# A change to a kernel

A Trainium2 kernel in raw Bass. Each change is traced through the code before it is run; then its result is given, and at the end why.

## The inputs

From the reference program:

~~~python
D_MODEL = 1024
BATCH = 1
SEQ = 512
DEPTH = 1
GRID_W = 64
CTX_LEN = 256
HEAD_DIM = 64
BRANCH_W = 256
N_BRANCH = 4
A_HQ = 4
A_HKV = 2
C_HQ = 4
C_HKV = 2
WINDOW = 128
Q_BLOCK = 128
F_GROUPS = 4
F_GROUP_W = 64
G_HEADS = 4
G_DK = 64
G_DV = 64
G_CHUNK = 32
N_EXPERTS = 16
N_GROUPS = 4
EXPERTS_PER_GROUP = N_EXPERTS // N_GROUPS
TOP_K = 2
D_EXPERT = 256
ROPE_THETA = 10000.0
EPS = 1e-6
MOD_CHUNKS = 6
IN_WIDTHS = (
    A_HQ * HEAD_DIM, A_HKV * HEAD_DIM, A_HKV * HEAD_DIM,
    F_GROUPS * F_GROUP_W,
    C_HQ * HEAD_DIM, C_HKV * HEAD_DIM, C_HKV * HEAD_DIM,
    G_HEADS * G_DK, G_HEADS * G_DK, G_HEADS * G_DK,
    G_HEADS * G_DV, G_HEADS * G_DV,
    N_BRANCH * D_MODEL,
)
IN_SPLITS = tuple(int(v) for v in np.cumsum(IN_WIDTHS)[:-1])
IN_COLS = int(sum(IN_WIDTHS))
kernel_name = 'hybrid_gated_branch_dit_trunk'
_drawn_inputs = setup_inputs
def setup_inputs(seed: int = 0) -> dict:
    key = jax.random.key(seed)
    ks = jax.random.split(key, 24)
    f32 = jnp.float32
    def nrm(k, shape, fan_in, gain=1.0):
        return jax.random.normal(k, shape, f32) * (gain * fan_in ** -0.5)
    def gain_vec(k, shape):
        return 1.0 + 0.05 * jax.random.normal(k, shape, f32)
    return {
        'x': jax.random.normal(ks[0], (BATCH, SEQ, D_MODEL), f32),
        'c': jax.random.normal(ks[1], (BATCH, D_MODEL), f32),
        'ctx': jax.random.normal(ks[2], (BATCH, CTX_LEN, D_MODEL), f32),
        'c_ctx': jax.random.normal(ks[3], (D_MODEL,), f32),
        'mod_w': nrm(ks[4], (DEPTH, D_MODEL, MOD_CHUNKS * D_MODEL), D_MODEL, 0.5),
        'mod_b': 0.01 * jax.random.normal(ks[5], (DEPTH, MOD_CHUNKS * D_MODEL), f32),
        'norm1_g': gain_vec(ks[6], (DEPTH, D_MODEL)),
        'norm2_g': gain_vec(ks[7], (DEPTH, D_MODEL)),
        'w_in': nrm(ks[8], (DEPTH, D_MODEL, IN_COLS), D_MODEL),
        'qnorm_a': gain_vec(ks[9], (DEPTH, HEAD_DIM)),
        'knorm_a': gain_vec(ks[10], (DEPTH, HEAD_DIM)),
        'qnorm_c': gain_vec(ks[11], (DEPTH, HEAD_DIM)),
        'knorm_c': gain_vec(ks[12], (DEPTH, HEAD_DIM)),
        'sink_c': 0.5 * jax.random.normal(ks[13], (DEPTH, C_HQ), f32),
        'hgrn_lb_logits': 0.5 * jax.random.normal(ks[14], (2, DEPTH, G_HEADS * G_DK), f32),
        'hgrn_onorm_g': gain_vec(ks[15], (DEPTH, G_DV)),
        'w_branch': nrm(ks[16], (DEPTH, N_BRANCH, BRANCH_W, D_MODEL), BRANCH_W),
        'w_out': nrm(ks[17], (DEPTH, D_MODEL, D_MODEL), D_MODEL),
        'router_w': nrm(ks[18], (D_MODEL, N_EXPERTS), D_MODEL),
        'router_b': 0.01 * jax.random.normal(ks[19], (N_EXPERTS,), f32),
        'moe_w1': nrm(ks[20], (DEPTH, N_EXPERTS, D_MODEL, D_EXPERT), D_MODEL),
        'moe_w3': nrm(ks[21], (DEPTH, N_EXPERTS, D_MODEL, D_EXPERT), D_MODEL),
        'moe_w2': nrm(ks[22], (DEPTH, N_EXPERTS, D_EXPERT, D_MODEL), D_EXPERT),
    }
def setup_inputs(seed=0):
    import zlib
    import numpy as np
    out = dict(_drawn_inputs(seed))
    spreads = {}
    factors = {'ctx': 3.568,
     'qnorm_a': 7.944,
     'knorm_a': 8.0,
     'qnorm_c': 7.936,
     'knorm_c': 7.038,
     'sink_c': 8.0,
     'hgrn_onorm_g': 4.815}
    for name, (base, spread) in spreads.items():
        noise = np.random.default_rng([zlib.crc32(name.encode()), seed]).standard_normal(out[name].shape)
        drawn = base * np.exp(spread * noise) if base else spread * noise
        out[name] = jnp.asarray(drawn.astype(out[name].dtype))
    for name, factor in factors.items():
        out[name] = (out[name] * factor).astype(out[name].dtype)
    return out
~~~

## The kernel

This version passes the check below. Parts that the changes do not touch are left out, as marked.

~~~python
from contextlib import ExitStack
import numpy as np
import concourse.bass as bass
from concourse import mybir
ALU = mybir.AluOpType
ACT = mybir.ActivationFunctionType
AX = mybir.AxisListType
F32 = mybir.dt.float32
P = 128
D = 1024
KD = D // P
SEQ, CTX = 512, 256
XT, CT = SEQ // P, CTX // P
NT = XT + CT
HD = 64
# ... lines 16 to 25 left out
CW = 512
RING = 3
GRID_W = 64
TABLE = ["ident", "tri_fw", "tri_bw", "rem_fw", "rem_bw", "win_prev", "win_next", "before", "ones", "iota"]
IND = len(TABLE) * P
LOW = IND + NCH
DFT = LOW + 16
TOK = DFT + 256
# ... lines 34 to 41 stand in the diff
GATE_ORDER = [3, 1, 0, 2]
def proj_groups():
    out = []
    for n, load in enumerate(LOADS):
        if load[0] != "in":
            continue
        c = load[1]
# ... lines 49 to 67 left out
def build(nc, A, out):
    ctx = ExitStack()
    with ctx:
        def sb(name, shape):
            return ctx.enter_context(nc.sbuf_tensor(name, shape, F32))
        def sem(name):
            return ctx.enter_context(nc.semaphore(name))
        tab = sb("tab", [P, TABW])
        rope = sb("rope", [P, XT, 2, 32])
        rows = sb("rows", [P, P])
# ... lines 78 to 83 stand in the diff
        gain4 = sb("gain4", [P, 4, HD])
        gain12 = sb("gain12", [P, 12, HD])
        onorm = sb("onorm", [P, HD])
        sink = sb("sink", [P, 4])
        rbias = sb("rbias", [P, NE])
        rw = sb("rw", [P, KD, NE])
        stat = sb("stat", [P, 64])
        mhalf = sb("mhalf", [P, 12])
# ... lines 92 to 100 left out
        def region(at, *shape):
            n = int(np.prod(shape))
            v = arena[:, at:at + n]
            if len(shape) == 1:
                return v
            names = "abcd"[:len(shape)]
            return v.rearrange(f"p ({' '.join(names)}) -> p {' '.join(names)}", **dict(zip(names, shape)))
        SLOT = (KD + 2) * CW
        R_RING, R_HT, R_HC, R1 = 0, 15360, 19456, 21504
        R_YT, R_QK, R_V, R_G = 27648, 31744, 36352, 37888
        ring = region(R_RING, RING, KD + 2, CW)
        hT = region(R_HT, KD, SEQ)
        hcT = region(R_HC, KD, CTX)
        xin = region(R1, NT, D)
        yT = region(R_YT, NB, 2, SEQ)
        fuT = yT[:, 1]
        qk = region(R_QK, NT, 12, HD)
        v = region(R_V, NT, BW)
        gf = region(R_G, NT, 512)
        kout = gf
# ... lines 121 to 127 stand in the diff
        hf, hlog, hrem, hcum, hncum = (region(R1 + a * 512, 512) for a in range(5))
        hk = region(R1 + 2560, 2, 512)
        egate = region(R1 + 3584, XT, BW)
        lb, omlb = region(R1 + 4608, 512), region(R1 + 5120, 512)
        Vexp = region(R1, 2, 4, NCH, HD)
# ... lines 133 to 138 stand in the diff
        rtmp = region(R_G + 4352, 4, 12, 32)
        qT = region(R_G, 4, SEQ)
        kT = region(R_G + 2048, 2, SEQ + CTX)
        Pr = region(R1, 2, 768)
        PT = region(R1 + 1536, 2, 768)
        yA = region(R1 + 3072, XT, BW)
        yC = region(R1 + 4096, XT, BW)
# ... lines 146 to 157 left out
        hg = region(R_HT, 2, D)
        hgT = region(R_HT + 2048, KD, P)
        PICKS = 4
        pick = region(R_HT + 3072, PICKS * XT * P // 2).bitcast(mybir.dt.bfloat16).rearrange("p (a t n) -> p a t n", a=PICKS, t=XT)
        ys = region(R_YT, 2, D)
        sl = region(R_YT + 2048, 2 * P)
        aT = region(R_YT + 2304, 2, P)
# ... lines 165 to 174 stand in the diff
        ps = ctx.enter_context(nc.psum_tensor("ps", [P, 8, 512], F32))
        def const(name):
            i = TABLE.index(name) * P
            return tab[:, i:i + P]
        ident = const("ident")
        rows_in, table_in, small_in = sem("rows_in"), sem("table_in"), sem("small_in")
        x_in = [sem(f"x_in{t}") for t in range(NT)]
        ring_in = [sem(f"ring_in{i}") for i in range(RING)]
        ring_used = [sem(f"ring_used{i}") for i in range(RING)]
        mrow_mm, mrow_ready, mrowT = sem("mrow_mm"), sem("mrow_ready"), sem("mrowT")
        macc_ready, macc_mm = sem("macc_ready"), sem("macc_mm")
        dft_in, wb_in, xr_in, out_done = sem("dft_in"), sem("wb_in"), sem("xr_in"), sem("out_done")
# ... lines 187 to 193 stand in the diff
        qkinT_done, qinT_ready, kinT_ready, hgrn1_done = sem("qkinT_done"), sem("qinT_ready"), sem("kinT_ready"), sem("hgrn1_done")
        vexp_ready, kv_done, state_step = sem("vexp_ready"), sem("kv_done"), sem("state_step")
        att_done, attm_ready, o_done, o_read, yG_ready = sem("att_done"), sem("attm_ready"), sem("o_done"), sem("o_read"), sem("yG_ready")
        fgc_done, gcs_ready, yF_done, yF_ready = sem("fgc_done"), sem("gcs_ready"), sem("yF_done"), sem("yF_ready")
        qk_norm, rope_done = sem("qk_norm"), sem("rope_done")
        qkT_mm, qkT_ready = sem("qkT_mm"), sem("qkT_ready")
        sc_done, neg_ready, p_ready, pt_mm, pt_act, pt_dve, pv_done, y_norm = (
            sem("sc_done"), sem("neg_ready"), sem("p_ready"), sem("pt_mm"), sem("pt_act"), sem("pt_dve"), sem("pv_done"), sem("y_norm"))
        yT_mm, yT_ready = sem("yT_mm"), sem("yT_ready")
        silu_q = sem("silu_q")
        gate_mm, th_ready, gm_ready, merged_add = sem("gate_mm"), sem("th_ready"), sem("gm_ready"), sem("merged_add")
        mod_ready, mcast_ready, mbc_mm, mbc_ready = sem("mod_ready"), sem("mcast_ready"), sem("mbc_mm"), sem("mbc_ready")
        wo_mm, wo_add, ssq2, xn2_done, x2T_mm, h2T_act, h2T_dve, masks_ready = (
            sem("wo_mm"), sem("wo_add"), sem("ssq2"), sem("xn2_done"), sem("x2T_mm"), sem("h2T_act"), sem("h2T_dve"), sem("masks_ready"))
        rt_mm, rt_exp, gate_ready = sem("rt_mm"), sem("rt_exp"), sem("gate_ready")
        xs_done, pos_mm, route_ready, slot_step = sem("xs_done"), sem("pos_mm"), sem("route_ready"), sem("slot_step")
        pick_ready, pick_mm, tok_ready, tok_step = sem("pick_ready"), sem("pick_mm"), sem("tok_ready"), sem("tok_step")
        hg_in = [sem(f"hg_in{i}") for i in range(2)]
        ys_out = [sem(f"ys_out{i}") for i in range(2)]
        yg_in = [[sem(f"yg_in{t}_{c}") for c in range(2)] for t in range(XT)]
        hg_mm, hgT_act, hgT_dve = sem("hg_mm"), sem("hgT_act"), sem("hgT_dve")
        a_mm, aT_ready, tokb_ready = sem("a_mm"), sem("aT_ready"), sem("tokb_ready")
        h_mm, silu_ready, a_done, y_mm, ys_done = sem("h_mm"), sem("silu_ready"), sem("a_done"), sem("y_mm"), sem("ys_done")
        shift_done = sem("shift_done")
        add_done, gather_go = sem("add_done"), sem("gather_go")
        root_ask, root_done = sem("root_ask"), sem("root_done")
        groups = proj_groups()
# ... lines 221 to 224 left out
        def last_group(chunk):
            return max(g for g, x in enumerate(groups) if x[1] == chunk) + 1
        def ring_value(n):
            return sum(32 if LOADS[m][0] == "gate" else 16 for m in range(n % RING, n + 1, RING))
        def used_value(n):
            return n // RING + 1
# ... lines 231 to 237 stand in the diff
            eng.wait_ge(route_ready, 1)
            n = eng.value_load(extra[0:1, 0:1], min_val=0, max_val=3)
            with eng.If(n > 0):
                with eng.Fori(1, n + 1) as r:
# ... lines 242 to 257 left out
        def _(sp):
            mw = A["mod_w"][0].rearrange("(k p) c -> p k c", p=P)
            wi = A["w_in"][0].rearrange("(k p) c -> p k c", p=P)
            wo = A["w_out"][0].rearrange("(k p) c -> p k c", p=P)
            def load(n):
                if n >= RING:
                    sp.wait_ge(ring_used[n % RING], used_value(n - RING))
                what, c = LOADS[n][0], LOADS[n][1]
                dst, ready = ring[:, n % RING, 0:KD, :], ring_in[n % RING]
                if what == "gate":
                    half = LOADS[n][2]
                    at = GATE0 + c * D + half * CW
                    sp.dma_start(dst, wi[:, :, at:at + CW]).then_inc(ready, 16)
                    sp.dma_start(ring[:, n % RING, KD:KD + 2, :],
                                 A["w_branch"][0, c].rearrange("(k p) n -> p k n", p=P)[:, :, half * CW:(half + 1) * CW]).then_inc(ready, 16)
                else:
                    src = {"mod": mw, "in": wi, "out": wo}[what]
                    sp.dma_start(dst, src[:, :, c * CW:(c + 1) * CW]).then_inc(ready, 16)
            def rowview(a):
                return a.rearrange("(k p) -> k p", p=P)
            sp.dma_start(rows[0:8, :], rowview(A["c"][0])).then_inc(rows_in, 16)
            sp.dma_start(rows[8:16, :], rowview(A["c_ctx"])).then_inc(rows_in, 16)
            sp.dma_start(rows[16:64, :], rowview(A["mod_b"][0])).then_inc(rows_in, 16)
# ... lines 281 to 295 stand in the diff
                sp.dma_start(gain4[:, i], A[name].partition_broadcast(P).rearrange("q a d -> q (a d)")).then_inc(small_in, 16)
            sp.dma_start(onorm[:, :], A["hgrn_onorm_g"].partition_broadcast(P).rearrange("q a d -> q (a d)")).then_inc(small_in, 16)
# ... lines 298 to 310 stand in the diff
            load(second_gate)
            load(second_gate + 1)
            sp.wait_ge(qkT_ready, 7)
            sp.dma_start(xr, A["x"][0].rearrange("(t p) d -> p t d", p=P)).then_inc(xr_in, 16)
            for n in range(second_gate + 2, N_OUT - 2):
                load(n)
            def load_expert(q, e):
                e = bass.ds(e, 1)
                sp.dma_start(w13[q][:, 0], A["moe_w1"][0, e].rearrange("e (k p) f -> p (e k) f", p=P)).then_inc(moe_in[q], 16)
                sp.dma_start(w13[q][:, 1], A["moe_w3"][0, e].rearrange("e (k p) f -> p (e k) f", p=P)).then_inc(moe_in[q], 16)
                for f in range(2):
                    sp.dma_start(w2[q][f], A["moe_w2"][0, e, f * P:(f + 1) * P].rearrange("e p d -> p (e d)")).then_inc(moe_in[q], 16)
# ... lines 323 to 326 left out
            sp.wait_ge(ring_used[(N_OUT - 1) % RING], used_value(N_OUT - 1))
# ... lines 328 to 330 left out
            for t in range(XT):
                if t == XT - 1:
                    for n in range(N_OUT, N_LOADS):
                        sp.wait_ge(ring_used[n % RING], used_value(n))
# ... lines 335 to 357 left out
        def _(pe):
            def mm(o, l, r, start, stop):
                return nc.tensor.matmul(o, l, r, start=start, stop=stop, skip_group_check=True)
            def turn(o, i, n=P):
# ... lines 362 to 408 stand in the diff
                        last = mm(ps[:, bank, 0:hi - lo], hcT[:, k, (t - XT) * P:(t - XT + 1) * P], w[:, lo:hi], k == 0, k == KD - 1)
                    else:
                        last = mm(ps[:, bank, 0:hi - lo], hT[:, k, t * P:(t + 1) * P], w[:, lo:hi], k == 0, k == KD - 1)
                last.then_inc(pj_mm, 1)
                if g + 1 == len(groups) or groups[g + 1][0] != n:
                    pe.wait_ge(pj_mm, g + 1)
                    nc.tensor.sem_inc(ring_used[slot], 1)
# ... lines 416 to 467 left out
            def chunk_out(t):
                if t == 0:
                    pe.wait_ge(state_step, 16 * (NT - 1) + 12)
# ... lines 471 to 473 left out
                for h in range(4):
                    par, pair = h % 2, h // 2
                    r = par * HD
                    bank, at = 2 + par, pair * HD
# ... lines 478 to 480 left out
                    for d in range(2):
                        for j in range(NCH):
                            slot = 4 * t + j + 1 if d == 0 else 16 - (4 * t + j)
# ... lines 484 to 487 left out
            def gate_part(g, part):
                b, half, j, n = gates[g]
                bank, flight = gate_bank(g)
                at = j * P
                if part == 0:
                    pe.wait_ge(ring_in[n % RING], ring_value(n))
# ... lines 494 to 504 left out
                if j == 3:
                    pe.wait_ge(gate_mm, g + 1)
                    nc.tensor.sem_inc(ring_used[n % RING], 1)
            def gate(g):
                gate_part(g, 0)
                gate_part(g, 1)
            def turn_y(j, bank):
                y, ft = (yG, yA, yC)[j // 2], j % 2
# ... lines 513 to 524 stand in the diff
                proj(12 + i)
                turn_qk_in(i)
                if i in (0, 4):
                    mod_sum(1 + i // 4)
            for pos in range(NT):
# ... lines 530 to 541 left out
            pe.wait_ge(pj_done, len(groups))
# ... lines 543 to 570 left out
            pe.wait_ge(qk_norm, NT)
# ... lines 572 to 647 left out
            def w_out(t):
                for half in range(2):
                    n, m = N_OUT + half, 2 * t + half
                    pe.wait_ge(ring_in[n % RING], ring_value(n))
# ... lines 652 to 680 left out
            for n in range(N_OUT, N_LOADS):
                nc.tensor.sem_inc(ring_used[n % RING], 1)
# ... lines 683 to 747 left out
            experts(0)
            extra_rounds(pe, experts)
        @block.scalar
        def _(act):
# ... lines 752 to 769 stand in the diff
                return A_(o, i, ACT.Copy)
# ... lines 771 to 777 stand in the diff
                                B[:, 0:256].rearrange("p (b a e) -> p b a e", b=2, a=2))
                if c == 3:
                    last = A_(gf[:, t, :], B, ACT.Exp, scale=-1.0)
                elif c == 2:
                    if t < XT:
                        copy(gq[:, t], B[:, 256:512])
                        A_(egate[:, t], B[:, 256:512], ACT.Exp, scale=-1.0)
# ... lines 785 to 805 left out
            def log_f(i):
# ... lines 807 to 809 left out
                A_(hlog, hf, ACT.Ln).then_inc(log_ready, 1)
            def exp_sums(i):
# ... lines 812 to 817 left out
                A_(hrem, ps[:, 0, :], ACT.Exp)
                last = A_(edec[:, t].rearrange("p a b -> p (a b)"), ps[:, 2, 0:16], ACT.Exp)
                if t < XT:
                    A_(hcum, ps[:, 1, :], ACT.Exp)
# ... lines 822 to 829 stand in the diff
                    log_f(0)
            for i, t in enumerate(order1):
                exp_sums(i)
                if i + 1 < NT:
# ... lines 834 to 840 left out
            def take_y(j, bank):
                act.wait_ge(yT_mm, j + 1)
                copy(yT[:, (3, 0, 2)[j // 2], j % 2, :], ps[:, bank, :]).then_inc(yT_ready, 1)
            def tanh(g):
# ... lines 845 to 847 left out
                A_(th[:, g % 2, :], ps[:, gate_bank(g)[0], :], ACT.Tanh, scale=0.5).then_inc(th_ready, 1)
# ... lines 849 to 860 left out
            for j in range(7):
                act.wait_ge(qkT_mm, j + 1)
                B = ps[:, 2 + j % 2, :]
# ... lines 864 to 878 left out
            for u, (br, h, t) in enumerate(units):
# ... lines 880 to 892 left out
                A_(Pr[:, u % 2, 0:w], S[:, lo:lo + w], ACT.Exp, bias=stat[:, b3:b3 + 1], scale=SCALE,
                   accum_out=stat[:, b3 + 1:b3 + 2]).then_inc(p_ready, 1)
# ... lines 895 to 905 left out
            def modulate_x2(t):
                act.wait_ge(x2T_mm, t + 1)
                for k in range(KD // 2):
                    last = A_(h2T[:, k, t * P:(t + 1) * P], ps[:, (0, 6)[t % 2], k * P:(k + 1) * P], ACT.Identity,
                              bias=modc[:, 3 * KD + k, 0:1], scale=A2[:, k:k + 1])
                last.then_inc(h2T_act, 1)
            for t in range(XT):
# ... lines 913 to 915 left out
                A_(junk, xr[:, t], ACT.Square, accum_out=stat[:, 32 + t:33 + t]).then_inc(ssq2, 1)
# ... lines 917 to 920 left out
            A_(rt[:, 0:64], ps[:, 4, 0:64], ACT.Exp, scale=-1.0).then_inc(rt_exp, 1)
            def experts(r):
                if not isinstance(r, int):
                    act.wait_ge(add_done, 2 * XT * r)
                def modulate(i, o):
                    act.wait_ge(hg_mm, nth(r, i, o))
                    for k in range(KD // 2):
                        last = A_(hgT[:, k, :], ps[:, 0, k * P:(k + 1) * P], ACT.Identity,
                                  bias=modc[:, 3 * KD + k, 0:1], scale=A2[:, k:k + 1])
# ... lines 930 to 933 left out
                def step(i, o):
                    act.wait_ge(h_mm, nth(r, i, o))
                    A_(sl, ps[:, 2, 0:256], ACT.Silu).then_inc(silu_ready, 1)
# ... lines 937 to 948 left out
        def _(dve):
            V = nc.vector
            steps = [0]
            def link(ins):
                steps[0] += 1
                ins.then_inc(dve_step, 1)
                dve.wait_ge(dve_step, steps[0])
            roots = [0]
            def rsqrt(o, i, inv):
                V.tensor_scalar(o, i, inv, EPS, ALU.mult, ALU.add).then_inc(root_ask, 1)
                roots[0] += 1
                dve.wait_ge(root_done, roots[0])
            dve.wait_ge(rowsT, 1)
            V.tensor_copy(cols[:, :], ps[:, 0, 0:80]).then_inc(cols_ready, 1)
            dve.wait_ge(cols_ready, 1)
# ... lines 964 to 985 stand in the diff
                V.tensor_copy(gain12[:, a:b, :], gain4[:, i:i + 1, :].broadcast_to([P, b - a, HD]))
            dve.wait_ge(lb_exp, 1)
            link(V.reciprocal(lb, omlb))
            link(V.tensor_tensor(omlb, omlb, lb, ALU.mult))
# ... lines 990 to 1012 left out
            V.sem_inc(silu_q, 1)
            for i, t in enumerate(order1):
# ... lines 1015 to 1023 left out
                if t < XT:
                    dve.wait_ge(qkinT_done, t + 1)
                    V.tensor_copy(kinT[t].rearrange("p a b -> p (a b)"), ps[:, 4, :]).then_inc(kinT_ready, 1)
# ... lines 1027 to 1031 left out
            for pos in range(NT):
                dve.wait_ge(kv_done, 2 * pos + 2)
                for c in range(NCH):
# ... lines 1035 to 1037 left out
                    for d in range(2):
                        t = (fw_tiles, bw_tiles)[d][pos]
                        j = c if d == 0 else NCH - 1 - c
                        for pair in range(2):
                            if n >= 4:
                                dve.wait_ge(state_step, n - 3)
                            V.scalar_tensor_tensor(H[:, 2 * d + pair, state_slot(i + 1), :],
                                                   H[:, 2 * d + pair, state_slot(i), :],
                                                   edec[:, t, 2 * d + pair, j:j + 1],
                                                   ps[:, 3 + d, pair * 256 + j * HD:pair * 256 + (j + 1) * HD],
# ... lines 1048 to 1054 stand in the diff
                link(V.tensor_scalar(acc, ring[:, slot, 0, :], cond[:, 0, 0:1], None, ALU.mult))
                for k in range(1, KD):
                    last = V.scalar_tensor_tensor(acc, ring[:, slot, k, :], cond[:, k, 0:1], acc, ALU.mult, ALU.add)
                    if k < KD - 1:
# ... lines 1059 to 1061 left out
                V.sem_inc(ring_used[slot], 1)
# ... lines 1063 to 1082 left out
            def gated(g):
                b, half, j, n = gates[g]
# ... lines 1085 to 1090 left out
            for t in range(8):
                if t < NT:
                    X = qk[:, t]
# ... lines 1094 to 1098 left out
                    V.tensor_tensor(X, X, gain12[:, :, :], ALU.mult).then_inc(qk_norm, 1)
# ... lines 1100 to 1102 left out
            def pt_copy(u):
# ... lines 1104 to 1110 left out
                else:
                    V.sem_inc(pt_dve, 1)
            def normalise(u):
# ... lines 1114 to 1120 left out
                V.tensor_scalar((yC if br else yA)[:, t, h * HD:(h + 1) * HD], ps[:, 4, 0:HD],
                                stat[:, b3 + 3:b3 + 4], None, ALU.mult).then_inc(y_norm, 1)
# ... lines 1123 to 1125 left out
            for u, (br, h, t) in enumerate(units):
# ... lines 1127 to 1136 left out
                if br:
                    link(V.tensor_scalar(stat[:, b3:b3 + 1], stat[:, b3:b3 + 1], SCALE, sink[:, h:h + 1], ALU.mult, ALU.max))
                    V.tensor_scalar(stat[:, b3:b3 + 1], stat[:, b3:b3 + 1], -1.0, None, ALU.mult).then_inc(neg_ready, 1)
                else:
                    V.tensor_scalar(stat[:, b3:b3 + 1], stat[:, b3:b3 + 1], -SCALE, None, ALU.mult).then_inc(neg_ready, 1)
# ... lines 1142 to 1154 left out
            V.tensor_scalar(mcast, modc[:, 16:24, 0:1].broadcast_to([P, KD, P]), 0.5, None, ALU.mult).then_inc(mcast_ready, 1)
            for g in range(16, 32):
                if g == 22:
                    dve.wait_ge(mbc_mm, 1)
                    dve.wait_ge(mbc_ready, 1)
                    V.tensor_copy(mcast, modc[:, 40:48, 0:1].broadcast_to([P, KD, P])).then_inc(mcast_ready, 1)
                gated(g)
            dve.wait_ge(xr_in, 16)
            def residual(m):
                t, half = m // 2, m % 2
# ... lines 1165 to 1176 left out
            for t in range(XT):
# ... lines 1178 to 1181 left out
                V.tensor_scalar(xn2[:, t], xr[:, t], stat[:, 32 + t:33 + t], None, ALU.mult).then_inc(xn2_done, 1)
# ... lines 1183 to 1243 left out
            V.sem_inc(ys_done, 2)
            V.sem_inc(ys_out[0], 16)
            V.sem_inc(ys_out[1], 16)
            tok_sum = rt[:, 600:604]
            V.tensor_copy(tokb[:, :], tab[:, TOK:TOK + 2 * XT]).then_inc(tokb_ready, 1)
            def experts(r):
# ... lines 1250 to 1256 left out
                def make_picks(first, count):
                    for e in range(first, first + count):
                        if e >= PICKS or not isinstance(r, int):
                            dve.wait_ge(pick_mm, NE * r + (e + 1 - PICKS))
                        V.tensor_tensor(pick[:, e % PICKS], const("iota").unsqueeze(1).broadcast_to([P, XT, P]),
                                        tE(posm)[:, :, e:e + 1].broadcast_to([P, XT, P]), ALU.is_equal).then_inc(pick_ready, 1)
                def take_tokens(f):
                    dve.wait_ge(pick_mm, NE * r + 4 * (f + 1))
                    V.tensor_reduce(tok_sum, ps[:, 3 + 4 * (f % 2), 8 * f:8 * f + 8].rearrange("p (e c) -> p e c", c=2),
                                    AX.X, ALU.add).then_inc(tok_step, 1)
# ... lines 1267 to 1284 left out
                def scale_outputs(i, o):
                    dve.wait_ge(y_mm, nth(r, i, o))
                    dve.wait_ge(ys_out[o % 2], 16 * nth(r, i, o, 2))
                    bank = 4 + 2 * (o % 2)
# ... lines 1289 to 1321 left out
        def _(pool):
            G = nc.gpsimd
            steps = [0]
            def link(ins):
                steps[0] += 1
                ins.then_inc(pool_step, 1)
                pool.wait_ge(pool_step, steps[0])
            roots = [0]
            def root(o):
                roots[0] += 1
                pool.wait_ge(root_ask, roots[0])
                G.tensor_tensor(o, o, mhalf[:, 0:o.shape[1]], ALU.pow).then_inc(root_done, 1)
# ... lines 1334 to 1355 stand in the diff
            pool.wait_ge(kq_ready, NT)
            pool.wait_ge(qkinT_done, XT)
            pool.wait_ge(pj_done, last_group(4))
            for s in range(2 * NT):
# ... lines 1360 to 1384 left out
            for g in range(8, 32):
                b, half, j, n = gates[g]
                ft = half * 4 + j
                pool.wait_ge(gm_ready, g + 1)
                G.tensor_tensor(merged[:, ft, :], merged[:, ft, :], gtmp[:, g % 2, :], ALU.add).then_inc(merged_add, 1)
# ... lines 1390 to 1392 left out
            G.tensor_copy(masks[:, 0], const("before"))
            G.tensor_copy(masks[:, 1], const("ones")).then_inc(masks_ready, 1)
            pool.wait_ge(xs_done, 16 * XT)
            def experts(r):
                for e in range(NE):
# ... lines 1398 to 1400 left out
                    G.sem_inc(gather_go, 1)
# ... lines 1402 to 1409 left out
                G.sem_inc(gather_go, 1)
# ... lines 1411 to 1419 left out
def shape_tables():
# ... lines 1421 to 1429 left out
    table = np.zeros((P, TABW), np.float64)
# ... lines 1431 to 1467 left out
~~~

## The check

Each version is built for the chip and then run in the instruction-level simulator with its race detector on. The run must end, and the outputs must be finite and agree with the reference within bounds. A version can fail by a data race, a semaphore race, a deadlock, NaN or inf, wrong values, a read of memory that it has not written, or a refusal by the build. The simulator fills memory that was never written with NaN and refuses most reads of bytes that still belong to an earlier tile. The race detector takes semaphore waits and drains, with what follows from them, as order. Queue order serves between TensorE's matmuls and transposes, except in the row-tile case below; on another engine it does not order a compute instruction's write after an earlier compute instruction's read, whatever the distance. It also counts as data races, when nothing orders them, two engines on one PSUM bank and 32-partition quadrant, reads included; two matmuls from different row tiles of one tiling mode into one bank and quadrant; and two Pool instructions in which different Q7 cores both read or both write the same 16 partitions, the cores being counted from each operand's start partition. A wait on an engine's compute instruction covers its earlier compute instructions. Most reads of SBUF or PSUM bytes last written under another tensor's name are refused, padding included.

## Change 1, to the kernel above

~~~diff
--- before.py
+++ after.py
@@ -34,8 +34,7 @@
 EOFF = TOK + 2 * XT
 TABW = EOFF + NE
 CAP = P
-LOADS = ([("mod", c) for c in range(4)]
-         + [("in", 3), ("mod", 4), ("in", 2), ("mod", 5), ("in", 4), ("mod", 6), ("in", 0), ("mod", 7), ("in", 1)]
+LOADS = ([("mod", 1), ("mod", 3), ("in", 3), ("in", 2), ("in", 4), ("mod", 6), ("in", 0), ("mod", 7), ("in", 1)]
          + [("mod", 8), ("mod", 9), ("gate", 3, 0), ("mod", 10), ("mod", 11), ("gate", 3, 1), ("gate", 1, 0), ("gate", 1, 1)]
          + [("gate", 0, 0), ("gate", 0, 1), ("gate", 2, 0), ("gate", 2, 1), ("out", 0), ("out", 1)])
 N_LOADS = len(LOADS)
@@ -78,6 +77,8 @@
         cols = sb("cols", [P, 80])
         econd = sb("econd", [P, 16])
         cond = sb("cond", [P, KD, 2])
+        condw = sb("condw", [P, KD, 32])
+        pick2 = sb("pick2", [P, 2])
         modc = sb("modc", [P, 48, 2])
         A1 = sb("A1", [P, KD, 2])
         A2 = sb("A2", [P, KD])
@@ -121,7 +122,7 @@
         gv = region(R_G + 3072, NT, BW)
         qinT = region(R_G + 4608, XT, 4, P)
         H = region(R_G + 6656, 4, 18, HD)
-        kinT = [region(R_RING + (1 + t // 2) * SLOT + KD * CW + (t % 2) * 4 * P, 4, P) for t in range(XT)]
+        kinT = [region(R_RING + (t // 2) * SLOT + KD * CW + (t % 2) * 4 * P, 4, P) for t in range(XT)]
         gq = region(R_YT, XT, BW)
         gg = region(R_YT + 2048, XT, BW)
         yG = gg
@@ -133,6 +134,7 @@
         attT = region(R1 + 2048, 2, 2, 2, P)
         osb = region(R1 + 3072, 4, HD)
         osq = region(R1 + 3328, 4, HD)
+        early = [region(R_G + 3072 + a * KD * CW, KD, CW) for a in range(2)]
         mrow = region(R_YT, 4, CW)
         macc = region(R_YT + 3072, 2, CW)
         nsq = region(R_G + 3584, 768)
@@ -165,10 +167,10 @@
         a_tok = region(R_YT + 2560, 2 * P)
         yg = [region(a, 2, D) for a in (R_G + 6656, R_G + 6656 + 2 * D, R_HT, R1)]
         WE = KD * FE
-        at1 = [R_G, 0, SLOT, 2 * SLOT]
+        at1 = [R_G, 2 * SLOT, 0, SLOT]
         w13 = [region(a, 2, KD, FE) for a in at1]
         w2 = [[region(a, D), region(b, D)] for a, b in
-              ((R_G + 2 * WE, R_G + 2 * WE + D), (R1 + 2048, R1 + 3072), (2 * WE, SLOT + 2 * WE), (2 * SLOT + 2 * WE, R_V))]
+              ((R_G + 2 * WE, R_G + 2 * WE + D), (R1 + 2048, R1 + 3072), (2 * SLOT + 2 * WE, 2 * WE), (SLOT + 2 * WE, R_V))]
         rt = region(R_HC, 2048)
         masks = region(R_HC + 1280, P).bitcast(mybir.dt.bfloat16).rearrange("p (a n) -> p a n", a=2)
         selb = region(R_HC + 1408, XT * NE // 2).bitcast(mybir.dt.bfloat16)
@@ -187,7 +189,8 @@
         moe_in = [sem(f"moe_in{q}") for q in range(4)]
         rowsT, cols_ready, econd_ready, cond_ready = sem("rowsT"), sem("cols_ready"), sem("econd_ready"), sem("cond_ready")
         a1_ready, ssq_done, xn_done = sem("a1_ready"), sem("ssq_done"), sem("xn_done")
-        xT_done, cT_done, hT_x, hT_c = sem("xT_done"), sem("cT_done"), sem("hT_x"), sem("hT_c")
+        early_in, first_half_in = [sem("early_in0"), sem("early_in1")], sem("first_half_in")
+        xT_done, raw_act, raw_dve, hT_x, hT_c, modc_step = sem("xT_done"), sem("raw_act"), sem("raw_dve"), sem("hT_x"), sem("hT_c"), sem("modc_step")
         pj_mm, pj_done, qk_zero = sem("pj_mm"), sem("pj_done"), sem("qk_zero")
         lb_zero, lb_exp, dve_step, act_step, pool_step = sem("lb_zero"), sem("lb_exp"), sem("dve_step"), sem("act_step"), sem("pool_step")
         f_ready, log_ready, cum_done, ex_ready, kq_ready = sem("f_ready"), sem("log_ready"), sem("cum_done"), sem("ex_ready"), sem("kq_ready")
@@ -231,7 +234,11 @@
         gates = gate_steps()
         fill = fillers()
         N_OUT = LOADS.index(("out", 0))
-        mods_late = [n for n, x in enumerate(LOADS) if x[0] == "mod"][4:]
+        FIRST_MODS = [0, 2, 1, 3]
+        def late_mod(m):
+            return LOADS.index(("mod", 4 + m))
+        def proj_bank(g):
+            return groups[g][3] if g < NT else 6 + g % 2
         def mod_acc(m):
             return (macc if m < 3 else gtmp)[:, m % 2, :]
         def extra_rounds(eng, body):
@@ -281,15 +288,22 @@
             sp.dma_start(rows[64:72, :], rowview(A["norm1_g"][0])).then_inc(rows_in, 16)
             sp.dma_start(rows[72:80, :], rowview(A["norm2_g"][0])).then_inc(rows_in, 16)
             sp.dma_start(tab[:, 0:P], A["table"][:, 0:P]).then_inc(rows_in, 16)
-            for n in range(3):
-                load(n)
-            sp.dma_start(tab[:, P:], A["table"][:, P:]).then_inc(table_in, 16)
             xs = A["x"][0].rearrange("(t p) d -> t p d", p=P)
             cs = A["ctx"][0].rearrange("(t p) d -> t p d", p=P)
-            for t in range(NT):
-                sp.dma_start(xin[:, t], xs[t] if t < XT else cs[t - XT]).then_inc(x_in[t], 16)
-                if t == 1:
-                    load(3)
+            for t in range(XT):
+                sp.dma_start(xin[:, t], xs[t]).then_inc(x_in[t], 16)
+            for a in range(2):
+                sp.dma_start(early[a], mw[:, :, 2 * a * CW:(2 * a + 1) * CW]).then_inc(early_in[a], 16)
+            sp.dma_start(ring[:, 2, 0:4, :], wi[:, 0:4, 3 * CW:4 * CW]).then_inc(first_half_in, 16)
+            for t in range(XT, NT):
+                sp.dma_start(xin[:, t], cs[t - XT]).then_inc(x_in[t], 16)
+            load(0)
+            load(1)
+            sp.dma_start(ring[:, 2, 4:KD, :], wi[:, 4:KD, 3 * CW:4 * CW]).then_inc(ring_in[2], 16)
+            sp.dma_start(tab[:, P:], A["table"][:, P:]).then_inc(table_in, 16)
+            for a in range(2):
+                sp.wait_ge(mrow_mm, a + 1)
+                sp.dma_start(early[a], mw[:, :, (4 + a) * CW:(5 + a) * CW]).then_inc(early_in[a], 16)
             sp.dma_start(rope[:, :, :, :], A["rope"].rearrange("(t p) f -> p t f", p=P)
                          .rearrange("p t (a f) -> p t a f", a=2)).then_inc(small_in, 16)
             for i, name in enumerate(["qnorm_a", "knorm_a", "qnorm_c", "knorm_c"]):
@@ -298,13 +312,12 @@
             sp.dma_start(sink[:, :], A["sink_c"].partition_broadcast(P).rearrange("q a d -> q (a d)")).then_inc(small_in, 16)
             sp.dma_start(rbias[:, :], A["router_b"].partition_broadcast(P)).then_inc(small_in, 16)
             sp.dma_start(rw[:, :, :], A["router_w"].rearrange("(k p) e -> p k e", p=P)).then_inc(small_in, 16)
-            for n in range(4, 6):
+            for n in range(3, 5):
                 load(n)
-            sp.wait_ge(xT_done, KD)
-            sp.wait_ge(cT_done, KD)
+            sp.wait_ge(xT_done, NT)
             sp.dma_start(lb, A["hgrn_lb_logits"].partition_broadcast(P).rearrange("q a b d -> q (a b d)")).then_inc(small_in, 16)
             second_gate = LOADS.index(("gate", 3, 1))
-            for n in range(6, second_gate):
+            for n in range(5, second_gate):
                 load(n)
             sp.wait_ge(yG_ready, XT)
             sp.dma_start(dftL, A["dft_long"].rearrange("c (s p) t -> p c s t", p=P)).then_inc(dft_in, 16)
@@ -362,47 +375,76 @@
                 return nc.tensor.transpose(o, i, ident[0:n, 0:n])
             pe.wait_ge(rows_in, 96)
             turn(ps[:, 0, 0:80], rows[0:80, :], 80).then_inc(rowsT, 1)
+            def turn_x(t):
+                pe.wait_ge(xn_done, t + 1)
+                if t in (2, 3, 5):
+                    pe.wait_ge(raw_act, t - 1 if t < XT else t)
+                    pe.wait_ge(raw_dve, t - 1 if t < XT else t)
+                first = 4 if t >= XT else 2 * (t % 2)
+                for k in range(KD):
+                    last = turn(ps[:, first + k // 4, (k % 4) * P:(k % 4 + 1) * P], xin[:, t, k * P:(k + 1) * P])
+                last.then_inc(xT_done, 1)
+            def first_mod(i):
+                if i < 2:
+                    pe.wait_ge(early_in[i], 16)
+                    w = early[i]
+                else:
+                    pe.wait_ge(ring_in[i - 2], ring_value(i - 2))
+                    w = ring[:, i - 2, 0:KD, :]
+                if i >= 1:
+                    pe.wait_ge(mrow_ready, i)
+                for half in range(2):
+                    for q in range(4):
+                        last = mm(ps[32 * q:32 * q + 32, 6, :], condw[:, 4 * half + q, :], w[:, 4 * half + q, :], half == 0, half == 1)
+                last.then_inc(mrow_mm, 1)
+                if i >= 2:
+                    pe.wait_ge(mrow_mm, i + 1)
+                    nc.tensor.sem_inc(ring_used[i - 2], 1)
+            def turn_mod(i):
+                pe.wait_ge(mrow_ready, i + 1)
+                for j in range(4):
+                    ct = 4 * FIRST_MODS[i] + j
+                    last = mm(ps[:, 7, 2 * ct:2 * ct + 2], mrow[:, i, j * P:(j + 1) * P], pick2[:, :], True, True)
+                last.then_inc(mrowT, 1)
             pe.wait_ge(cond_ready, 1)
-            for n in range(4):
-                pe.wait_ge(ring_in[n % RING], ring_value(n))
-                for k in range(KD):
-                    last = mm(ps[0:2, 4 + n, :], cond[:, k, :], ring[:, n % RING, k, :], k == 0, k == KD - 1)
-                last.then_inc(mrow_mm, 1)
-                pe.wait_ge(mrow_mm, n + 1)
-                nc.tensor.sem_inc(ring_used[n % RING], 1)
-            for ct in range(16):
-                if ct % 4 == 0:
-                    pe.wait_ge(mrow_ready, ct // 4 + 1)
-                last = turn(ps[:, 1, 2 * ct:2 * ct + 2], mrow[0:2, ct // 4, (ct % 4) * P:(ct % 4 + 1) * P], 2)
-            last.then_inc(mrowT, 1)
+            for t in range(XT):
+                turn_x(t)
+            first_mod(0)
+            turn_mod(0)
+            first_mod(1)
+            turn_mod(1)
             def mod_sum(m):
                 pe.wait_ge(macc_ready, m + 1)
                 for j in range(4):
                     last = mm(ps[:, 5, 4 * m + j:4 * m + j + 1], mod_acc(m)[:, j * P:(j + 1) * P], const("ones")[:, 0:1], True, True)
                 last.then_inc(macc_mm, 1)
-            for k in range(KD):
-                if k == 0:
-                    pe.wait_ge(xn_done, NT)
-                if k >= 2:
-                    pe.wait_ge(hT_x, k - 1)
-                for t in range(XT):
-                    last = turn(ps[:, 2 + k % 2, t * P:(t + 1) * P], xin[:, t, k * P:(k + 1) * P])
-                last.then_inc(xT_done, 1)
-                if k >= 2:
-                    pe.wait_ge(hT_c, k - 1)
-                for t in range(CT):
-                    last = turn(ps[:, 4 + k % 2, t * P:(t + 1) * P], xin[:, XT + t, k * P:(k + 1) * P])
-                last.then_inc(cT_done, 1)
+            def proj_first(g):
+                n, c, kind, t = groups[g]
+                if g == 2:
+                    pe.wait_ge(first_half_in, 16)
+                for k in range(4):
+                    if g == 2:
+                        pe.wait_ge(hT_x, k + 1)
+                    if g == 0:
+                        pe.wait_ge(hT_c, k + 1)
+                    rows_of = hcT[:, k, (t - XT) * P:(t - XT + 1) * P] if t >= XT else hT[:, k, t * P:(t + 1) * P]
+                    mm(ps[:, proj_bank(g), :], rows_of, ring[:, n % RING, k, :], k == 0, False)
             def proj(g):
                 n, c, kind, t = groups[g]
                 slot = n % RING
                 pe.wait_ge(ring_in[slot], ring_value(n))
-                if g >= 2:
+                if g in (6, 7):
+                    pe.wait_ge(a1_ready, 2)
+                if g >= 8:
                     pe.wait_ge(pj_done, g - 1)
-                bank = 6 + g % 2
+                bank = proj_bank(g)
                 lo, hi = {0: (256, 512), 2: (0, 256), 4: (0, 256)}.get(c, (0, 512)) if t >= XT else {1: (256, 512)}.get(c, (0, 512))
-                for k in range(KD):
+                for k in range(4 if g < NT else 0, KD):
                     w = ring[:, slot, k, :]
+                    if g == 0:
+                        pe.wait_ge(hT_c, k + 1)
+                    if g == 2:
+                        pe.wait_ge(hT_x, k + 1)
                     if kind == "feat":
                         last = mm(ps[:, bank, :], w[:, t * P:(t + 1) * P], hT[:, k, :], k == 0, k == KD - 1)
                     elif t >= XT:
@@ -513,12 +555,22 @@
                 for t in range(XT):
                     last = turn(ps[:, bank, t * P:(t + 1) * P], y[:, t, ft * P:(ft + 1) * P])
                 last.then_inc(yT_mm, 1)
-            pe.wait_ge(hT_x, KD)
-            pe.wait_ge(hT_c, KD)
-            pe.wait_ge(table_in, 16)
+            proj_first(2)
+            proj_first(3)
+            turn_x(4)
+            proj_first(4)
+            turn_x(5)
+            proj_first(5)
+            first_mod(2)
+            turn_mod(2)
+            proj_first(0)
+            first_mod(3)
+            turn_mod(3)
+            proj_first(1)
             for g in range(12):
                 proj(g)
                 if g == 9:
+                    pe.wait_ge(table_in, 16)
                     mod_sum(0)
             for i in range(NT):
                 log_sums(i)
@@ -752,18 +804,43 @@
             A_ = nc.scalar.activation
             act.wait_ge(cols_ready, 1)
             A_(econd[:, :], cols[:, 0:16], ACT.Exp, scale=-1.0).then_inc(econd_ready, 1)
-            for t in range(NT):
+            def raw_x(t):
+                act.wait_ge(xT_done, t + 1)
+                dst = hT[:, 0:4, t * P:(t + 1) * P] if t < XT else hcT[:, 0:4, (t - XT) * P:(t - XT + 1) * P]
+                A_(dst, ps[:, 4 if t >= XT else 2 * (t % 2), :].rearrange("p (k n) -> p k n", k=4), ACT.Copy).then_inc(raw_act, 1)
+            def sum_squares(t):
                 act.wait_ge(x_in[t], 16)
+                if t:
+                    act.wait_ge(ssq_done, t)
                 A_(gf[:, 0:2, :].rearrange("p a b -> p (a b)"), xin[:, t], ACT.Square,
                    accum_out=stat[:, t:t + 1]).then_inc(ssq_done, 1)
-                act.wait_ge(ssq_done, t + 1)
-            for n in range(4):
-                act.wait_ge(mrow_mm, n + 1)
-                A_(mrow[0:2, n, :], ps[0:2, 4 + n, :], ACT.Copy).then_inc(mrow_ready, 1)
+            def mod_rows(i):
+                act.wait_ge(mrow_mm, i + 1)
+                A_(mrow[:, i, :], ps[:, 6, :], ACT.Copy).then_inc(mrow_ready, 1)
+            def modulate_ctx(k):
+                A_(hcT[:, k, :], hcT[:, k, :], ACT.Identity, bias=modc[:, k, 1:2], scale=A1[:, k, 1:2]).then_inc(hT_c, 1)
+            for t in range(XT):
+                sum_squares(t)
+                if t >= 2:
+                    raw_x(t - 2)
+            raw_x(2)
+            raw_x(3)
+            mod_rows(0)
+            mod_rows(1)
+            sum_squares(4)
+            sum_squares(5)
+            raw_x(4)
+            raw_x(5)
             act.wait_ge(a1_ready, 1)
-            for k in range(KD):
-                act.wait_ge(xT_done, k + 1)
-                A_(hT[:, k, :], ps[:, 2 + k % 2, :], ACT.Identity, bias=modc[:, k, 0:1], scale=A1[:, k, 0:1]).then_inc(hT_x, 1)
+            act.wait_ge(raw_act, NT)
+            for k in range(4):
+                modulate_ctx(k)
+            mod_rows(2)
+            mod_rows(3)
+            act.wait_ge(a1_ready, 2)
+            act.wait_ge(raw_dve, NT)
+            for k in range(4, KD):
+                modulate_ctx(k)
             act.wait_ge(lb_zero, 1)
             A_(omlb, omlb, ACT.Exp).then_inc(lb_exp, 1)
             def copy(o, i):
@@ -771,7 +848,7 @@
             def take(g):
                 n, c, kind, t = groups[g]
                 act.wait_ge(pj_mm, g + 1)
-                B = ps[:, 6 + g % 2, :]
+                B = ps[:, proj_bank(g), :]
                 heads = lambda a, b: B[:, a:b].rearrange("p (h e) -> p h e", e=HD)
                 def queries(first):
                     return copy(qk[:, t, first:first + 4, :].rearrange("p (a b) e -> p b a e", a=2),
@@ -822,8 +899,7 @@
                     last = A_(hncum, ps[:, 1, :], ACT.Exp, scale=-1.0)
                 last.then_inc(ex_ready, 1)
             act.wait_ge(qk_zero, 1)
-            act.wait_ge(xT_done, KD)
-            act.wait_ge(cT_done, KD)
+            act.wait_ge(xT_done, NT)
             for g in range(12):
                 take(g)
                 if g == 9:
@@ -964,22 +1040,50 @@
             dve.wait_ge(econd_ready, 1)
             link(V.tensor_scalar(econd[:, :], econd[:, :], 1.0, None, ALU.add))
             link(V.reciprocal(econd[:, :], econd[:, :]))
-            V.tensor_tensor(cond[:, :, :].rearrange("p k s -> p s k"), econd[:, :].rearrange("p (s k) -> p s k", s=2),
-                            cols[:, 0:16].rearrange("p (s k) -> p s k", s=2), ALU.mult).then_inc(cond_ready, 1)
-            for t in range(NT):
-                if t % 2 == 0:
-                    dve.wait_ge(ssq_done, t + 2)
-                    rsqrt(stat[:, t:t + 2], stat[:, t:t + 2], 1.0 / D)
+            link(V.tensor_tensor(cond[:, :, :].rearrange("p k s -> p s k"), econd[:, :].rearrange("p (s k) -> p s k", s=2),
+                                 cols[:, 0:16].rearrange("p (s k) -> p s k", s=2), ALU.mult))
+            link(V.memset(condw[:, :, :], 0.0))
+            V.tensor_reduce(pick2[:, :], ident.rearrange("p (q c) -> p c q", q=4)[:, 0:2, :], AX.X, ALU.add)
+            V.tensor_copy(condw[:, :, 0:2], cond[:, :, :]).then_inc(cond_ready, 1)
+            def raw_x(t):
+                dve.wait_ge(xT_done, t + 1)
+                dst = hT[:, 4:KD, t * P:(t + 1) * P] if t < XT else hcT[:, 4:KD, (t - XT) * P:(t - XT + 1) * P]
+                V.tensor_copy(dst, ps[:, 5 if t >= XT else 2 * (t % 2) + 1, :].rearrange("p (k n) -> p k n", k=4)).then_inc(raw_dve, 1)
+            def normalise_x(t):
+                dve.wait_ge(ssq_done, t + 1)
+                rsqrt(stat[:, t:t + 1], stat[:, t:t + 1], 1.0 / D)
                 V.tensor_scalar(xin[:, t], xin[:, t], stat[:, t:t + 1], None, ALU.mult).then_inc(xn_done, 1)
-            dve.wait_ge(mrowT, 1)
-            link(V.tensor_tensor(modc[:, 0:16, :], ps[:, 1, 0:32].rearrange("p (c s) -> p c s", s=2),
-                                 cols[:, 16:32].unsqueeze(2).broadcast_to([P, 16, 2]), ALU.add))
-            V.scalar_tensor_tensor(A1[:, :, :], modc[:, 8:16, :], 1.0, cols[:, 64:72].unsqueeze(2).broadcast_to([P, KD, 2]),
-                                   ALU.add, ALU.mult).then_inc(a1_ready, 1)
-            dve.wait_ge(a1_ready, 1)
-            for k in range(KD):
-                dve.wait_ge(cT_done, k + 1)
-                V.tensor_scalar(hcT[:, k, :], ps[:, 4 + k % 2, 0:256], A1[:, k, 1:2], modc[:, k, 1:2], ALU.mult, ALU.add).then_inc(hT_c, 1)
+            def half_mods(half):
+                dve.wait_ge(mrowT, 2 * half + 2)
+                got = ps[:, 7, 0:32].rearrange("p (c s) -> p c s", s=2)
+                c = slice(4 * half, 4 * half + 4)
+                c8 = slice(8 + 4 * half, 12 + 4 * half)
+                V.tensor_tensor(modc[:, c, :], got[:, c, :], cols[:, 16 + 4 * half:20 + 4 * half].unsqueeze(2).broadcast_to([P, 4, 2]), ALU.add)
+                V.tensor_tensor(modc[:, c8, :], got[:, c8, :], cols[:, 24 + 4 * half:28 + 4 * half].unsqueeze(2).broadcast_to([P, 4, 2]),
+                                ALU.add).then_inc(modc_step, 1)
+                dve.wait_ge(modc_step, half + 1)
+                V.scalar_tensor_tensor(A1[:, c, :], modc[:, c8, :], 1.0, cols[:, 64 + 4 * half:68 + 4 * half].unsqueeze(2).broadcast_to([P, 4, 2]),
+                                       ALU.add, ALU.mult).then_inc(a1_ready, 1)
+                dve.wait_ge(a1_ready, half + 1)
+            def modulate_x(k):
+                V.tensor_scalar(hT[:, k, :], hT[:, k, :], A1[:, k, 0:1], modc[:, k, 0:1], ALU.mult, ALU.add).then_inc(hT_x, 1)
+            for t in range(XT):
+                normalise_x(t)
+                if t >= 1:
+                    raw_x(t - 1)
+            raw_x(3)
+            half_mods(0)
+            dve.wait_ge(raw_act, XT)
+            for k in range(4):
+                modulate_x(k)
+            normalise_x(4)
+            normalise_x(5)
+            raw_x(4)
+            raw_x(5)
+            half_mods(1)
+            dve.wait_ge(raw_dve, XT)
+            for k in range(4, KD):
+                modulate_x(k)
             dve.wait_ge(small_in, 160)
             V.tensor_tensor(omlb, lb, lb, ALU.subtract).then_inc(lb_zero, 1)
             for a, b, i in ((0, 4, 0), (4, 6, 1), (6, 10, 2), (10, 12, 3)):
@@ -1048,7 +1152,7 @@
                                                    ALU.mult, ALU.add).then_inc(state_step, 1)
                             n += 1
             def mod_partial(m):
-                n = mods_late[m]
+                n = late_mod(m)
                 slot, acc = n % RING, mod_acc(m)
                 dve.wait_ge(ring_in[slot], ring_value(n))
                 dve.wait_ge(macc_mm, m - 1)
@@ -1334,22 +1438,26 @@
             link(G.memset(mhalf[:, :], -0.5))
             link(G.memset(qk[:, XT:NT, 0:4, :], 0.0))
             G.memset(qk[:, XT:NT, 6:10, :], 0.0).then_inc(qk_zero, 1)
-            for t in range(0, NT, 2):
-                root(stat[:, t:t + 2])
+            for t in range(NT):
+                root(stat[:, t:t + 1])
             def mod_partial(m):
-                n = mods_late[m]
-                slot, acc = n % RING, mod_acc(m)
+                acc = mod_acc(m)
                 pool.wait_ge(cond_ready, 1)
-                pool.wait_ge(ring_in[slot], ring_value(n))
-                if m >= 2:
+                if m < 2:
+                    pool.wait_ge(early_in[m], 32)
+                    w = early[m]
+                else:
+                    n = late_mod(m)
+                    pool.wait_ge(ring_in[n % RING], ring_value(n))
                     pool.wait_ge(macc_mm, m - 1)
-                w = ring[:, slot, 0:KD, :]
+                    w = ring[:, n % RING, 0:KD, :]
                 link(G.tensor_tensor(w, w, cond[:, :, 0:1].broadcast_to([P, KD, CW]), ALU.mult))
                 link(G.tensor_tensor(w[:, 0:4], w[:, 0:4], w[:, 4:8], ALU.add))
                 link(G.tensor_tensor(w[:, 0:2], w[:, 0:2], w[:, 2:4], ALU.add))
                 G.tensor_tensor(acc, w[:, 0], w[:, 1], ALU.add).then_inc(macc_ready, 1)
                 pool.wait_ge(macc_ready, m + 1)
-                G.sem_inc(ring_used[slot], 1)
+                if m >= 2:
+                    G.sem_inc(ring_used[n % RING], 1)
             for m in range(3):
                 mod_partial(m)
             pool.wait_ge(table_in, 16)
~~~

### Trace

1. Hunks in order.
- `LOADS`: mods 0, 2, 4, 5 leave the ring; 25 loads instead of 29.
- New tensors `condw`, `pick2`. `kinT`, `at1` and `w2` move by one slot.
- New `early` buffers at R_G+3072. New semaphores `early_in`, `first_half_in`, `raw_act`, `raw_dve`, `modc_step`; `cT_done` goes.
- `FIRST_MODS`, `late_mod`, `proj_bank` (tile number for the first six groups, else 6 + g%2).
- SP: new DMA order, with early reloads after `mrow_mm`.
- PE: `turn_x`, `first_mod`, `turn_mod`, `proj_first`; `proj` is split.
- ACT: raw copies from banks 0/2/4, square sums, mod rows from bank 6, ctx modulation.
- DVE: `condw`, `pick2`, raw copies from banks 1/3/5, `half_mods` from bank 7, `modulate_x`.
- Pool: per-tile roots; the first two partial mods read `early`.

2. Ring arithmetic. The new indices are mod1=0, mod3=1, in3=2, in2=3, in4=4, mod6=5, gate(3,0)=11, gate(3,1)=14. Four fewer loads moves every later slot down by one modulo 3: `kinT` 1+t//2 becomes t//2, `at1` becomes 2S, 0, S, and the `w2` pairs follow. For slot 2, `ring_value(2)` is 16 and the second-half DMA adds exactly 16 to `ring_in[2]`; the first half uses `first_half_in`. `load(5)` waits `ring_used[2]` at 1, from the end of the in3 groups. The counts agree.

3. Does SP deadlock? Loads 0 and 1 wait for nothing. The reloads need `mrow_mm` 1 and 2, hence x tiles 0-3, `early_in` at 16 and `mrow_ready` 1; all those DMAs are issued earlier. `load(3)` and `load(4)` need `first_mod(2)` and `first_mod(3)`, whose weights are already requested. `small_in` gets rope 1, gains 4, onorm, sink, rbias, rw, lb = 10 increments of 16 = 160. It proceeds.

4. Early memory. R_G+3072 = 40960, plus 8192, ends at 49152, exactly where `H` ends (44544+4608). `gf` ends at 40960. `gv` (40960 to 42496) and `qinT` (42496 to 44544) lie in `early[0]`. Can ACT write `gv` while Pool reduces `early[0]`? PE waits `macc_ready` 1 in `mod_sum(0)` after `proj(9)`, while chunk 4 starts at group 12, so the take follows Pool's last read. The `H` steps follow `kv_done`, after `mod_sum(1)` has waited for `macc_ready` 2. Where the initial `H` states are written is left out, so nothing is inferred from it.

5. `early_in[a]`: PE waits 16; the second DMA starts only after `mrow_mm` a+1; Pool waits 32. No two DMAs share the count in flight.

6. `first_mod`: `mm(ps[32 * q:32 * q + 32, 6, :], condw[:, 4 * half + q, :], ...)` has K=128, so there is one row tile and four column tiles. The Trainium skill's PSUM page has flags act per bank and quadrant: half 0 starts each quadrant and half 1 adds. All 128 partitions get written. `pick2[p, c]` is 1 where p%32 == c, so `turn_mod` sums the four partials and transposes. Its start flag clears bits in bank 7, not the data of earlier columns. `cond_ready` sits on the last DVE instruction and covers `pick2`. Values are right.

7. Bank 6 reuse: `first_mod(i)` waits `mrow_ready` i. Bank 7: DVE `half_mods(0)` reads it after `mrowT` 2, and PE's next write, `turn_mod(2)`, comes after `proj_first(2)` waited `hT_x` 1, which DVE issues after `half_mods(0)`. `half_mods(1)` is covered by `pe.wait_ge(a1_ready, 2)` before group 7. Both close.

8. Banks 0-3. `turn_x(2)` waits `raw_act` 1 and `raw_dve` 1; `turn_x(3)` waits 2 and 2. `proj_first(2)` writes a bank in 0-3 after `hT_x` 1; DVE's `raw_x(3)` precedes that, and `dve.wait_ge(raw_act, XT)` brings ACT's fourth copy into the order. Closed for groups 2 to 5.

9. Banks 4 and 5. `turn_x(4)` writes both. `turn_x(5)` waits `raw_act` 5 and `raw_dve` 5, so tile 4's copies are done. Tile 5's copies then read bank 4 on ACT and bank 5 on DVE: `V.tensor_copy(dst, ps[:, 5 if t >= XT else ...` increments `raw_dve` to 6.

10. Who writes banks 4 and 5 next? Groups 0-5 use `groups[g][3]`, the tile. Part of `proj_groups` is left out, but only `if g == 0:` waits on `hT_c` and only g == 2 on `hT_x`. `proj_first(2)` to `proj_first(5)` run with no `hT_c` wait, so a context tile there would be read unmodulated or unwritten. Hence groups 0 and 1 hold tiles 4 and 5, and one of `proj_first(0)` and `proj_first(1)` writes bank 5.

11. Is DVE's `raw_x(5)` ordered before that write? PE's waits after `turn_x(5)`:
- `proj_first(5)`: none.
- `first_mod(2)`: `ring_in[0]`, `mrow_ready` 2, `mrow_mm` 3.
- `turn_mod(2)`: `mrow_ready` 3.
- `proj_first(0)`: `hT_c` 1 to 4.
- `first_mod(3)`, `turn_mod(3)`: `ring_in[1]`, `mrow_ready` 3 and 4, `mrow_mm` 4.
- `proj_first(1)`: none.

12. Follow those into ACT. `hT_c` 1 to 4 come from `modulate_ctx(0..3)`, behind `a1_ready` 1 and `raw_act` 6. `mod_rows(2)` and `mod_rows(3)` wait only `mrow_mm`. `act.wait_ge(raw_dve, NT)` stands after both, before `modulate_ctx(4)`, which raises `hT_c` to 5. `a1_ready` 1 is from `half_mods(0)`, before `normalise_x(4)` and `raw_x(5)` on DVE. The latest DVE event PE holds is `raw_dve` 5 (tile 4), with `xn_done` 6; both precede `raw_x(5)`.

13. Could SP or Pool carry the order? `ring_in[0]` and `ring_in[1]` are loads 0 and 1, issued without a DVE dependence on tile 5. Pool's last root of an x tile precedes `raw_x(5)`. Neither does. The first PE wait that implies `raw_dve` 6 is `hT_c` 5 in `proj(0)`, after both `proj_first` calls.

14. So PE writes bank 5, all four quadrants, while nothing orders DVE's read of the same bank. ACT's long work would probably delay PE in time, but that is not a semaphore order. Bank 4 is different: ACT reads it, and `hT_c` 1 follows `raw_act` 6. If group 0 is tile 5, the bank 5 write comes even earlier.

15. Remaining places: `proj` k=4..7 continues with start false on banks 0-5, with no intervening start there. `mod_sum(0)` in bank 5 follows `pj_done` 8. `lb` lands on xin[4] after `xT_done` 6. The `modc` and `A1` slices match their halves. Nothing earlier fails.

16. Forecast: a PSUM data race on bank 5 between DVE's copy of tile 5 and PE's `proj_first` for the context tile assigned to that bank. It lacks an order on every schedule; deadlock, build and value suspicions closed.

Verdict before the run: it fails with a data race (chance of passing: 8 in 100).

### Result

The version failed with a data race.

~~~text
PsumBankConflict: PSUM bank conflict (core 0): PE WRITE(ps) and the earlier DVE READ(ps) both use PSUM bank 5, partitions 0-31, and nothing orders them: the earlier instruction is DVE instruction #32 and engine PE is only synchronized with DVE instructions through #31.
Prior Instruction I-4352 : DVE TensorCopy wait:S[xT_done]>=6 out=[dt.float32@arena_set+20608:[[49152, 128], [256, 4], [1, 128]]] in=[dt.float32@ps_set+2560:[[4096, 128], [1, 512]]]  update:S[raw_dve]++1
Current Instruction I-529 :  PE Matmult out=[dt.float32@ps_set+2560:[[4096, 128], [1, 512]]] in=[dt.float32@arena_set+10240:[[49152, 128], [1, 512]], dt.float32@arena_set+19584:[[49152, 128], [1, 128]]] start_tensor_calc=True stop_tensor_calc=False tile_size=(128, 128) tile_position=(0, 0) 
~~~

## Trying a fix

Step 11 found this. DVE #32 is `raw_x(5)`, reading bank 5 (`ps` offset 2560) and raising `raw_dve` to 6; PE's I-529 is tile 5's `proj_first`, with `hcT` offset 19584 and weights at 10240 in slot 2. PE holds DVE only through #31.

~~~diff
--- before.py
+++ after.py
@@ -564,4 +564,5 @@
             first_mod(2)
             turn_mod(2)
+            pe.wait_ge(raw_dve, NT)
             proj_first(0)
             first_mod(3)
~~~

The wait for `raw_dve` 6 stands before both context calls, so it orders DVE's read before bank 5 is written whichever of them holds tile 5. It cannot deadlock: `raw_x(5)` needs `xT_done` 6, `ssq_done` 6, Pool's root and `mrowT` 2, none of which depends on `proj_first(0)`. ACT's read of bank 4 is already covered by `hT_c`. The remaining risk is a later fault, in the moved memory or left-out lines, that this race hid. Chance of passing: 86 in 100.

The patched version passed the check.

The run confirms that with the wait on `raw_dve` the check reports no fault, in the bank or in what it had hidden; the patched version was not run on a chip. The wait cures the race. It gives up the overlap of DVE's tile 5 copy with `proj_first(0)`. If group 1 holds tile 5, the wait could stand before `proj_first(1)`, which no run tested.

## Why change 1 failed

The deciding rule is in the Trainium skill's PSUM page: two engines on one bank and quadrant must be ordered, whichever of them reads. On a chip an overlap raises `PSUM_COLLISION` and spoils the read, and an early write replaces transposed data. Whether ACT's and PE's work in between always hides it is not run.

Before the change, DVE alone evacuated the context transposes in banks 4 and 5, and PE's `pe.wait_ge(hT_c, KD)` before the projections covered its last read. The projections then wrote banks 6 and 7.

The trace in hindsight. The forecast was right, by the real cause. Steps 11 to 14 decided it: no PE wait after `turn_x(5)` implies `raw_dve` 6 before `proj_first(0)` and `proj_first(1)`.

False step:
- Step 1, "25 loads instead of 29": the lists count 23 and 27.

Step 2's "moves every later slot down by one" holds from in4 on, where the shift is four indices. It does not hold for in2, which goes from index 6 to 3 and keeps slot 0.

Step 10 inferred the group order from the waits, since part of `proj_groups` is left out. The message confirms tile 5 in bank 5, but does not say whether it is group 0 or 1. Step 4 also leaned on unprinted take code for `gv`. The patched version's pass supports its closure in the simulator. It supports step 7's closure of bank 7 as well, since the patch adds no wait between `half_mods(0)` and `turn_mod(2)`.

To carry over. When PSUM banks are reused in a reordered PE stream and two engines evacuate each tile, check for the next writer of every bank that its waits cover the last tile's copy on each reading engine, not the previous tile's. A semaphore raised by one evacuating engine covers the other only if it was raised after that engine waited for the other's copy, directly or through a third engine; otherwise the next writer needs another wait that covers it.
